# A change to a kernel

A Trainium2 kernel in Tile. Each change is traced through the code before it is run; then its result is given, and at the end why.

## The inputs

From the reference program:

~~~python
D_MODEL = 1024
BATCH = 1
SEQ = 512
DEPTH = 1
MEM_LEN = 256
POOL_WIDTH = D_MODEL // 2
POOL_WINDOWS = (2, 4, 8, 16)
POOL_GROUPS = len(POOL_WINDOWS)
POOL_GROUP_WIDTH = POOL_WIDTH // POOL_GROUPS
DIFF_HEADS = 4
DIFF_HEAD_DIM = 64
DIFF_V_DIM = 2 * DIFF_HEAD_DIM
Q_WIDTH = DIFF_HEADS * 2 * DIFF_HEAD_DIM
ATTN_WIDTH = DIFF_HEADS * DIFF_V_DIM
MIX_WIDTH = POOL_WIDTH + ATTN_WIDTH
IN_PROJ_WIDTH = POOL_WIDTH + 2 * Q_WIDTH + ATTN_WIDTH + MIX_WIDTH
Q_BLOCK = 128
ROPE_THETA = 10000.0
CROSS_HEADS = 4
CROSS_HEAD_DIM = D_MODEL // CROSS_HEADS
D_FF = 4 * D_MODEL
NORM_EPS = 1e-6
NEG_BIG = -1e30
kernel_name = "hybrid_pool_diffattn_gated_block"
_drawn_inputs = setup_inputs
def setup_inputs(seed: int = 0) -> dict:
    key = jax.random.key(seed)
    ks = jax.random.split(key, 24)
    f32 = jnp.float32
    def nrm(k, shape, scale):
        return jax.random.normal(k, shape, f32) * scale
    def gain(k, shape):
        return 1.0 + 0.02 * jax.random.normal(k, shape, f32)
    L = DEPTH
    return {
        "x": jax.random.normal(ks[0], (BATCH, SEQ, D_MODEL), f32),
        "mem": jax.random.normal(ks[1], (BATCH, MEM_LEN, D_MODEL), f32),
        "g_mix": gain(ks[2], (L, D_MODEL)),
        "w_in": nrm(ks[3], (L, D_MODEL, IN_PROJ_WIDTH), D_MODEL ** -0.5),
        "w_pool": nrm(ks[4], (L, POOL_GROUPS, POOL_GROUP_WIDTH, POOL_GROUP_WIDTH), POOL_GROUP_WIDTH ** -0.5),
        "pool_scale": gain(ks[5], (L, POOL_WIDTH)),
        "lambda_q1": nrm(ks[6], (L, DIFF_HEAD_DIM), 0.1),
        "lambda_k1": nrm(ks[7], (L, DIFF_HEAD_DIM), 0.1),
        "lambda_q2": nrm(ks[8], (L, DIFF_HEAD_DIM), 0.1),
        "lambda_k2": nrm(ks[9], (L, DIFF_HEAD_DIM), 0.1),
        "g_subln": gain(ks[10], (L, DIFF_V_DIM)),
        "w_out": nrm(ks[11], (L, MIX_WIDTH, D_MODEL), MIX_WIDTH ** -0.5),
        "g_cross": gain(ks[12], (L, D_MODEL)),
        "g_mem": gain(ks[13], (L, D_MODEL)),
        "w_cq": nrm(ks[14], (L, D_MODEL, D_MODEL), D_MODEL ** -0.5),
        "w_ckv": nrm(ks[15], (L, D_MODEL, 2 * D_MODEL), D_MODEL ** -0.5),
        "w_co": nrm(ks[16], (L, D_MODEL, D_MODEL), D_MODEL ** -0.5),
        "g_mlp": gain(ks[17], (L, D_MODEL)),
        "w_up": nrm(ks[18], (L, D_MODEL, D_FF), D_MODEL ** -0.5),
        "w_down": nrm(ks[19], (L, D_FF, D_MODEL), D_FF ** -0.5),
        "g_final": gain(ks[20], (D_MODEL,)),
    }
def setup_inputs(seed=0):
    import zlib
    import numpy as np
    out = dict(_drawn_inputs(seed))
    spreads = {}
    factors = {'g_mix': 4.334,
     'pool_scale': 8.0,
     'lambda_q1': 6.903,
     'lambda_k2': 8.0,
     'g_subln': 24.222,
     'g_cross': 8.0,
     'g_mem': 8.0,
     'g_mlp': 12.853,
     'g_final': 8.795}
    for name, (base, spread) in spreads.items():
        noise = np.random.default_rng([zlib.crc32(name.encode()), seed]).standard_normal(out[name].shape)
        drawn = base * np.exp(spread * noise) if base else spread * noise
        out[name] = jnp.asarray(drawn.astype(out[name].dtype))
    for name, factor in factors.items():
        out[name] = (out[name] * factor).astype(out[name].dtype)
    return out
~~~

## The kernel

This version passes the check below.

~~~python
import heapq
import math
from contextlib import ExitStack, nullcontext
import numpy as np
import concourse.bass as bass
import concourse.tile as tile
from concourse import mybir
from concourse._compat import with_exitstack
F32 = mybir.dt.float32
F32R = mybir.dt.float32r
AF = mybir.ActivationFunctionType
ALU = mybir.AluOpType
AX = mybir.AxisListType
P = 128
T = 512
D = 1024
KC = D // P
NT = T // P
M = 256
MT = M // P
FF = 4096
NG = FF // (P * KC)
H = 4
EPS = 1e-6
LAM_INIT = 0.8 - 0.6 * math.exp(-0.3 * 0)
WINDOWS = (2, 4, 8, 16)
PAD = 16
START, SPACE, SOFTMAX, ATTEND, FINISH, POOLING = 20, 6, 15, 3, 6, 23
MEMIN, EARLY, LATE = 16, [4, 5, 6, 0, 1], [2, 7, 3]
WARM = 8
ON_POOL = (1, 3, 5, 7), (1, 3, 5)
STAT1, STATM, TURN = 16, 20, 5
RIGHT_START, RIGHT_SPACE = 12, 10
CO_ORDER = 0, 4, 1, 5, 2, 6, 3, 7
PARTS = "A11", "A12", "A21", "A22"
ORDER = "A11", "A12", "s1", "s2", "s3", "A22", "s4"
FIRST_ORDER = "A11", "s1", "A12", "s2", "s3", "A22", "s4"
PLAN = "k0 q0 q1 k1 q2 q3 g4 k2 g5 g6 k3 g7 u0 u1 u2 u3 g0 g1 g2 g3"
G_MIX, G_CROSS, G_MEM, G_MLP, PSCALE, GSUB, LAMS = 0, 8, 16, 24, 32, 36, 37
NG_COL = LAMS
NVEC = 4 * 64
COS, SIN, MASK, RCNT = 0, 512, 1024, 1536
NCST = RCNT + 4 * PAD
@with_exitstack
def block_kernel(ctx: ExitStack, tc: tile.TileContext, x0g, xT, memT, wv, wm, wst, wcq, wdn, wckv, wpool, vecs, csts, idn, gfin, out):
    nc = tc.nc
    ctx.enter_context(tc.manual_schedule(engines={mybir.EngineType.PE}))
    pool = ctx.enter_context(tc.tile_pool(name="sb", bufs=1))
    early = ExitStack()
    apool = early.enter_context(tc.tile_pool(name="early", bufs=1))
    mid, late = {}, {}
    psum = ctx.enter_context(tc.tile_pool(name="ps", bufs=1, space=bass.MemoryType.PSUM))
    nc.scalar.add_instruction(
        mybir.InstLoadActFuncSet(
            name=nc.get_next_instruction_name(), act_func_set_id=6, ins=[], outs=[],
            engine=mybir.EngineType.Activation,
        )
    )
    uid = [0]
    def nm(s):
        uid[0] += 1
        return f"{s}_{uid[0]}"
    EARLY_TAGS = ("at", "gate", "padu", "pad", "cst")
    LATE_TAGS = ("mraw", "mhl", "sums", "few")
    MID_TAGS = ("mfac", "mraw")
    def sb(tag, shape, bufs, dt=F32):
        if tag in MID_TAGS and not late:
            return mid["pool"].tile(shape, dt, tag=tag, name=nm(tag), bufs=bufs)
        p = apool if tag in EARLY_TAGS else late["pool"] if tag in LATE_TAGS else pool
        return p.tile(shape, dt, tag=tag, name=nm(tag), bufs=bufs)
    def tmp(dt=F32):
        return sb("tmp", [P, T], 10, dt)
    def small(n=1):
        return sb("small", [P, 4], 24)[:, :n]
    def pair(tag, bufs):
        return sb(tag, [P, 2, T], bufs, F32R)
    def ps(tag, bufs):
        return psum.tile([P, T], F32, tag=tag, name=nm(tag), bufs=bufs)
    def acc():
        return ps("acc", 2)
    def f(ap):
        return ap.bitcast(F32)
    V = nc.vector
    G = nc.gpsimd
    WPOOL = ()
    ROPE_E, MERGE_E, MLO_E, ZLO_E = G, G, G, G
    S = nc.scalar
    def mm3(o, lh, ll, rh, rl, start, stop):
        nc.tensor.matmul(o, lh, rh, start=start, stop=False)
        nc.tensor.matmul(o, lh, rl, start=False, stop=False)
        nc.tensor.matmul(o, ll, rh, start=False, stop=stop)
    def split(hi, lo, src, eng=V):
        S.copy(hi, src)
        eng.tensor_tensor(lo, src, f(hi), op=ALU.subtract)
    home = sb("vx", [P, 608], 1)
    vx = home[:, :NG_COL + T]
    vec = vx[:, :NG_COL]
    cst = sb("cst", [P, NCST], 1)
    nc.sync.dma_start(vx, x0g)
    cos_r = cst[:, COS:COS + T]
    sin_r = cst[:, SIN:SIN + T]
    mask = cst[:, MASK:MASK + T]
    ident = sb("ident", [P, P], 1)
    idle = tmp(mybir.dt.bfloat16)
    V.memset(idle, 0.0)
    warm = ps("acc", 2)
    for j in range(WARM):
        nc.tensor.matmul(warm, idle[:, :P], idle, start=j == 0, stop=j == WARM - 1)
    eps = home[:, 560:561]
    V.memset(eps, EPS)
    one_f = sb("onef", [P, P], 1)
    V.memset(one_f, 1.0)
    ones = sb("ones", [P, P], 1, F32R)
    V.tensor_copy(ones, one_f)
    blocks = []
    def add(src):
        blocks.append(src)
        return len(blocks) - 1
    raw, ready = {}, {}
    def fetch(key, src, tag, bufs):
        if key not in raw:
            raw[key] = sb(tag, [P, D], bufs)
            nc.sync.dma_start(raw[key], src)
        return raw[key]
    def part(key, name):
        return (wcq if key[0] == "cq" else wst)[4 * key[1] + PARTS.index(name)]
    def load(i):
        if i >= len(blocks):
            return
        key = blocks[i]
        if isinstance(key, tuple):
            name, n = key[2], 3 if key[0] == "cq" else 5
            if name in ("s1", "s3"):
                first, then = ("A22", "A21") if name == "s1" else ("A21", "A11")
                if key not in raw:
                    r = fetch(key, part(key, first), "mraw", n)
                    nc.gpsimd.dma_start(r, part(key, then), accum_op=ALU.add)
            elif name in PARTS:
                fetch(key, part(key, name), "mraw" if name == "A11" else "wraw", n if name == "A11" else 3)
        elif i < 2 and i not in raw:
            r = raw[i] = sb("wraw", [P, D], 3)
            nc.sync.dma_start(r[:, :T], blocks[i][:, :T])
            load_x(2 * i + 1)
            nc.sync.dma_start(r[:, T:], blocks[i][:, T:])
        else:
            fetch(i, blocks[i], "wraw", 3)
    def combined(key):
        if key[2] in ("s2", "s4"):
            r = raw[key[:2] + ("s1",)]
            V.tensor_tensor(r, r, raw[key[:2] + ("A11" if key[2] == "s2" else "A12",)], op=ALU.add)
            return r
        return raw[key]
    def prep(i):
        if i >= len(blocks) or i in ready:
            return
        load(i)
        r = combined(blocks[i]) if isinstance(blocks[i], tuple) else raw[i]
        if i in SPARE:
            hi, lo = (sb("mix", [P, 2, T], 8, F32R).rearrange("p a t -> p (a t)") for _ in range(2))
        elif i >= FIRST_UP and (i - FIRST_UP + 4) % 5 > 2:
            hi = sb("mhl", [P, D], 4, F32R)
            lo = sb("mhl", [P, D], 4, F32R)
        else:
            hi = sb("whi", [P, D], 3, F32R)
            lo = sb("wlo", [P, D], 3, F32R)
        if i == 0:
            V.tensor_copy(hi[:, :T], r[:, :T])
            V.tensor_tensor(lo[:, :T], r[:, :T], f(hi[:, :T]), op=ALU.subtract)
            split(hi[:, T:], lo[:, T:], r[:, T:])
        elif i == 1:
            for c in (slice(T), slice(T, D)):
                split(hi[:, c], lo[:, c], r[:, c])
        else:
            split(hi, lo, r, G if i in WPOOL else V)
        ready[i] = (hi, lo)
    def weights(i):
        far = 4 if i >= FIRST_UP else 0
        for j in range(i, i + 4 + far):
            if j < FIRST_CQ or (mid if j < FIRST_UP else late):
                load(j)
        for j in range(i, i + 3 + far // 2):
            if j < FIRST_CQ or (mid if j < FIRST_UP else late):
                prep(j)
        return ready.pop(i)
    def rsqrt(dst, ssum, scale, v, l, by=None):
        V.tensor_scalar(v, ssum, scale, EPS, op0=ALU.mult, op1=ALU.add)
        S.activation(l, ssum, AF.Ln, bias=eps, scale=scale)
        S.activation(dst, l, AF.Exp, scale=-0.5)
        S.activation(l, dst, AF.Square)
        V.scalar_tensor_tensor(l, l, -0.5, v, op0=ALU.mult, op1=ALU.mult)
        if by is not None:
            by(dst)
        V.scalar_tensor_tensor(dst, l, 1.5, dst, op0=ALU.add, op1=ALU.mult)
    def split_sq(sq, w, eng=V):
        hi = tmp(F32R)[:, :w]
        lo = tmp(F32R)[:, :w]
        split(hi, lo, sq, eng)
        return hi, lo
    def bcast_sum(o, hi, lo):
        nc.tensor.matmul(o, ones, hi, start=True, stop=False)
        nc.tensor.matmul(o, ones, lo, start=False, stop=True)
    def rstd_full(sp, scratch, w=T):
        o = ps("tr", 2)[:, :w]
        bcast_sum(o, *sp)
        r = sb("rstd", [P, w], 1) if w == T else sb("mrstd", [P, w + 48], 1)[:, :w]
        rsqrt(r, o, 1.0 / D, scratch, tmp()[:, :w])
        return r
    def rstd_rows(sp, n):
        hi, lo = sp
        o = ps("tr", 2)
        for i in range(n):
            c = slice(i * P, (i + 1) * P)
            nc.tensor.matmul(o[:, 2 * i:2 * i + 2], hi[:, c], ones[:, :2], start=True, stop=False)
            nc.tensor.matmul(o[:, 2 * i:2 * i + 2], lo[:, c], ones[:, :2], start=False, stop=True)
        r = sb("rrow", [P, 16], 2)[:, :2 * n]
        rsqrt(r, o[:, :2 * n], 1.0 / D, sb("rscr", [P, 8], 4)[:, :2 * n], sb("rscr", [P, 8], 4)[:, :2 * n])
        return r
    def accumulate(ss, k, src, w=T):
        if k == 0:
            S.activation(ss, src, AF.Square)
        else:
            sq = tmp()[:, :w]
            S.activation(sq, src, AF.Square)
            V.tensor_tensor(ss, ss, sq, op=ALU.add)
    def scaled(hi, lo, src, g):
        S.activation(hi, src, AF.Copy, scale=g)
        V.scalar_tensor_tensor(lo, src, g, f(hi), op0=ALU.mult, op1=ALU.subtract)
    clock = [0]
    due = []
    def after(steps, fn, *args):
        heapq.heappush(due, (clock[0] + steps, uid[0], fn, args))
        uid[0] += 1
    def run_due():
        while due and due[0][0] <= clock[0]:
            _, _, fn, args = heapq.heappop(due)
            fn(*args)
    def tick(n=1):
        for _ in range(n):
            clock[0] += 1
            run_due()
    def flush():
        while due:
            clock[0] = max(clock[0], due[0][0])
            run_due()
    def tile_mm(o, w, rhs, ks=range(KC), first=True, last=True):
        ks = list(ks)
        for n, k in enumerate(ks):
            c = slice(k * P, (k + 1) * P)
            mm3(o, w[0][:, c], w[1][:, c], rhs[k][0], rhs[k][1],
                first and n == 0, last and n == len(ks) - 1)
            tick()
    WU, WQ, WK, WGATE, WOUT, WCO = 0, 4, 8, 12, 20, 28
    base = {"u": WU, "q": WQ, "k": WK, "g": WGATE}
    plan = [(e[0], int(e[1])) for e in
            PLAN.split()]
    where = {}
    for k in range(4):
        where["v", k] = add(wv[k])
    for kind, m in plan:
        where[kind, m] = add(wm[base[kind] + m])
    for m in range(KC):
        where["out", m] = add(wm[WOUT + m])
    for m in range(KC):
        where["mk", m] = add(wckv[m])
    for half in range(2):
        for k in range(4):
            where["mv", half, k] = add(wckv[KC + 4 * half + k])
    FIRST_CQ = len(blocks)
    for n in range(2):
        for name in ORDER:
            where["cq", n, name] = add(("cq", n, name))
    for m in CO_ORDER:
        where["co", m] = add(wm[WCO + m])
    FIRST_UP = len(blocks)
    for g in range(NG):
        for n in (2 * g, 2 * g + 1):
            for name in FIRST_ORDER if n == 0 else ORDER:
                where["up", n, name] = add(("up", n, name))
        for m in range(KC):
            where["dn", g, m] = add(wdn[KC * g + m])
    SPARE = [where["dn", NG - 1, m] for m in (4, 6, 7)]
    def W(*key):
        return weights(where[key])
    xr = {0: vx[:, NG_COL:]}
    xg = {}
    ss = sb("ss", [P, T], 1)
    st = {}
    def load_x(k):
        xr[k] = tmp()
        nc.sync.dma_start(xr[k], xT[:, k, :])
    def x_in(k):
        pr = pair("xg", 8)
        scaled(pr[:, 0, :], pr[:, 1, :], xr[k], vec[:, G_MIX + k:G_MIX + k + 1])
        xg[k] = (pr[:, 0, :], pr[:, 1, :])
    load(0)
    x_in(0)
    prep(0)
    x_in(1)
    load_x(2)
    load(1)
    for k in range(4, KC):
        load_x(k)
        if k % 2:
            load(k // 2)
    nc.sync.dma_start(cst, csts)
    nc.sync.dma_start(ident, idn)
    def lambdas():
        lvec = tmp()[:, :NVEC]
        nc.gpsimd.dma_start(lvec, vecs)
        few = sb("lam", [P, 16], 1)
        lam, lsum, gsub = few[:, :4], few[:, 4:8], few[:, 8:9]
        for j in range(2):
            b = 128 * j
            V.tensor_tensor(lvec[:, b:b + 64], lvec[:, b:b + 64], lvec[:, b + 64:b + 128], op=ALU.mult)
            V.tensor_reduce(lsum[:, j:j + 1], lvec[:, b:b + 64], axis=AX.X, op=ALU.add)
            S.activation(lam[:, j:j + 1], lsum[:, j:j + 1], AF.Exp)
        V.tensor_tensor(lam[:, 2:3], lam[:, 0:1], lam[:, 1:2], op=ALU.subtract)
        V.tensor_scalar(lam[:, 3:4], lam[:, 2:3], LAM_INIT, None, op0=ALU.add)
        V.tensor_scalar(gsub, vec[:, GSUB:GSUB + 1], 1.0 - LAM_INIT, None, op0=ALU.mult)
        st["lam"], st["gsub"] = lam[:, 3:4], gsub
    def v_proj():
        o = [ps("sc", 3), ps("sc", 3), ps("sc", 3), ps("av", 1)]
        tbs = [slice(i * P, (i + 1) * P) for i in range(NT)]
        for b in range(4):
            wh, wl = W("v", b)
            for kk in range(2):
                k = 2 * b + kk
                if k not in xg:
                    x_in(k)
                c = slice(kk * T, (kk + 1) * T)
                for i, tb in enumerate(tbs):
                    nc.tensor.matmul(o[i], xg[k][0][:, tb], wh[:, c], start=k == 0, stop=False)
                for i, tb in enumerate(tbs):
                    nc.tensor.matmul(o[i], xg[k][1][:, tb], wh[:, c], start=False, stop=False)
                for i, tb in enumerate(tbs):
                    nc.tensor.matmul(o[i], xg[k][0][:, tb], wl[:, c], start=False, stop=k == KC - 1)
                accumulate(ss, k, xr[k])
        sp = split_sq(ss, T)
        def stats():
            r = rstd_full(sp, ss)
            st["rstd"] = r
            rr = rstd_rows(sp, NT)
            V.tensor_tensor(cos_r, cos_r, r, op=ALU.mult)
            V.tensor_tensor(sin_r, sin_r, r, op=ALU.mult)
            vs = []
            for i in range(NT):
                vh = sb("vr", [P, T], 8, F32R)
                vl = sb("vr", [P, T], 8, F32R)
                scaled(vh, vl, o[i], rr[:, 2 * i:2 * i + 1])
                vs.append((vh, vl))
            st["v"] = vs
            lambdas()
        after(3, stats)
    def qk_proj(which, h):
        o = acc()
        tile_mm(o, W(which, h), xg)
        a, b = tmp(), tmp()
        for j in range(4):
            S.copy(b[32 * (j ^ 1):32 * (j ^ 1) + 32, :], o[32 * j:32 * j + 32, :])
        V.tensor_tensor(a, o, cos_r, op=ALU.mult)
        ROPE_E.tensor_tensor(b, b, sin_r, op=ALU.mult)
        nc.gpsimd.tensor_tensor(a, a, b, op=ALU.add)
        s = pair("s", 6)
        top, bot = slice(0, 64), slice(64, 128)
        S.copy(s[top, 0, :], a[top, :])
        V.tensor_tensor(s[bot, 0, :], a[top, :], f(s[top, 0, :]), op=ALU.subtract)
        S.copy(s[bot, 1, :], a[bot, :])
        V.tensor_tensor(s[top, 1, :], a[bot, :], f(s[bot, 1, :]), op=ALU.subtract)
        st[which, h] = s
        if which == "k":
            z = pair("s", 6)
            nc.sync.dma_start(f(z[top, :, :]), f(s[bot, :, :]))
            nc.sync.dma_start(f(z[bot, :, :]), f(s[top, :, :]))
            st["z", h] = z
    def scores(h, i):
        q, k, z = st["q", h], st["k", h], st["z", h]
        n = P * (i + 1)
        tb = slice(i * P, (i + 1) * P)
        es, sm = [], small(2)
        for c in range(2):
            o = ps("sc", 3)
            nc.tensor.matmul(o[:, :n], q[:, c, tb], k[:, c, :n], start=True, stop=False)
            nc.tensor.matmul(o[:, :n], q[:, c, tb], z[:, c, :n], start=False, stop=True)
            e, mn = tmp(), small()
            with tc.high_priority():
                V.tensor_tensor_reduce(e[:, :n], o[:, :n], mask[:, T - n:], -0.125, 3.0e38,
                                       ALU.add, ALU.min, mn)
                S.activation(e[:, :n], e[:, :n], AF.Exp, bias=mn, scale=-1.0, accum_out=sm[:, c:c + 1])
            es.append(e)
        V.reciprocal(sm, sm)
        V.tensor_tensor(sm[:, 1:2], sm[:, 1:2], st["lam"], op=ALU.mult)
        S.activation(es[1][:, :n], es[1][:, :n], AF.Copy, scale=sm[:, 1:2])
        V.scalar_tensor_tensor(es[0][:, :n], es[0][:, :n], sm[:, 0:1], es[1][:, :n],
                               op0=ALU.mult, op1=ALU.subtract)
        after(SOFTMAX, flip, h, i, es[0])
    def flip(h, i, a):
        if i == 0:
            st["at", h] = (sb("at", [P, NT, T], 2, F32R), sb("at", [P, NT, T], 2, F32R))
        at = st["at", h]
        n = P * (i + 1)
        tr = ps("tr", 2)
        for b in range(i + 1):
            nc.tensor.transpose(tr[:, b * P:(b + 1) * P], a[:, b * P:(b + 1) * P], ident)
        src = tr[:, :n].rearrange("p (b t) -> p b t", t=P)
        split(at[0][:, :i + 1, i * P:(i + 1) * P], at[1][:, :i + 1, i * P:(i + 1) * P], src)
        if i == NT - 1:
            after(ATTEND, attend, h)
    def attend(h):
        at = st["at", h]
        o = ps("av", 1)
        e = slice(h * P, (h + 1) * P)
        for b in range(NT):
            vh, vl = st["v"][b]
            mm3(o[:, b * P:], vh[:, e], vl[:, e], at[0][:, b, b * P:], at[1][:, b, b * P:],
                b == 0, b == NT - 1)
        sq = tmp()
        S.activation(sq, o, AF.Square)
        sp = split_sq(sq, T)
        def finish():
            s = ps("tr", 2)
            bcast_sum(s, *sp)
            y = tmp()
            rsqrt(y, s, 1.0 / P, sq, tmp(),
                  lambda r: V.scalar_tensor_tensor(r, o, st["gsub"], r, op0=ALU.mult, op1=ALU.mult))
            merge(4 + h, y)
        after(FINISH, finish)
    gate, mixed, pooled = {}, {}, {}
    def gate_proj(m):
        o = acc()
        tile_mm(o, W("g", m), xg)
        g = sb("gate", [P, T], 3)
        V.tensor_tensor(g, o, st["rstd"], op=ALU.mult)
        t = tmp()
        S.activation(t, g, AF.Abs)
        S.activation(t, t, AF.Exp, scale=-1.0)
        S.activation(t, t, AF.Ln, bias=one_f[:, 0:1])
        V.scalar_tensor_tensor(g, g, 0.0, t, op0=ALU.min, op1=ALU.subtract)
        S.activation(g, g, AF.Exp)
        gate[m] = g
        if m in pooled:
            merge(m, pooled[m])
    def merge(m, y):
        eng = MERGE_E if m < 4 else V
        eng.tensor_tensor(y, y, gate.pop(m), op=ALU.mult)
        pr = pair("mix", 8)
        split(pr[:, 0, :], pr[:, 1, :], y, MLO_E if m < 4 else V)
        mixed[m] = (pr[:, 0, :], pr[:, 1, :])
    def pool_weights():
        r = sb("wraw", [P, D], 3)[:, :T]
        nc.sync.dma_start(r, wpool)
        p = pair("s", 6)
        split(p[:, 0, :], p[:, 1, :], r)
        st["wp"] = p
    def u_proj(g):
        if g == 0:
            pool_weights()
        w = WINDOWS[g]
        o = acc()
        tile_mm(o, W("u", g), xg)
        u = sb("padu", [P, PAD + T], 2)
        V.memset(u[:, :PAD], 0.0)
        V.tensor_tensor(u[:, PAD:], o, st["rstd"], op=ALU.mult)
        cur, step = u, 1
        while step < w:
            nxt = sb("pad", [P, PAD + T], 2)
            V.memset(nxt[:, :PAD], 0.0)
            nc.gpsimd.tensor_tensor(nxt[:, PAD:], cur[:, PAD:], cur[:, PAD - step:PAD + T - step], op=ALU.add)
            cur, step = nxt, 2 * step
        z = tmp()
        V.scalar_tensor_tensor(z[:, PAD:], cur[:, 2 * PAD:], 1.0 / w, u[:, 2 * PAD:],
                               op0=ALU.mult, op1=ALU.subtract)
        V.tensor_tensor(z[:, :PAD], cur[:, PAD:2 * PAD], cst[:, RCNT + PAD * g:RCNT + PAD * (g + 1)], op=ALU.mult)
        V.tensor_tensor(z[:, :PAD], z[:, :PAD], u[:, PAD:2 * PAD], op=ALU.subtract)
        sp = split_sq(z, T, ZLO_E)
        after(POOLING, pool_mix, g, sp)
    def pool_mix(g, sp):
        y = ps("tr", 2)
        c = slice(g * P, (g + 1) * P)
        mm3(y, st["wp"][:, 0, c], st["wp"][:, 1, c], sp[0], sp[1], True, True)
        if g % 2 == 0:
            st["pooled"] = sb("s", [P, 2, T], 6)
        t = st["pooled"][:, g % 2, :]
        S.activation(t, y, AF.Copy, scale=vec[:, PSCALE + g:PSCALE + g + 1])
        pooled[g] = t
        if g in gate:
            merge(g, t)
    v_proj()
    tiles = {"q": lambda m: qk_proj("q", m), "k": lambda m: qk_proj("k", m), "g": gate_proj, "u": u_proj}
    for n, (kind, m) in enumerate(plan):
        if n == 2:
            for j in range(H * NT):
                after(START + SPACE * j, scores, j // NT, j % NT)
        tiles[kind](m)
    res = {}
    def residual(m, o):
        t = res[m]
        V.tensor_tensor(t, o, t, op=ALU.add)
    def projection(key, rhs, early, late, done, between=None, order=range(KC)):
        held = []
        for m in order[:3]:
            w = W(key, m)
            o = ps("sc", 3)
            tile_mm(o, w, rhs, early, True, False)
            held.append((o, w))
        if between:
            between()
        for m, (o, w) in zip(order, held):
            tile_mm(o, w, rhs, late, False, True)
            done(m, o)
        for m in order[3:]:
            o = acc()
            tile_mm(o, W(key, m), rhs, early + late)
            done(m, o)
    def mem_in():
        mg = {}
        sm = sb("ssm", [P, M], 1)
        for k2 in range(KC // 2):
            t = st["mem"][k2 // 2][:, k2 % 2 * T:(k2 % 2 + 1) * T]
            pr = pair("s", 6)
            for kk in range(2):
                k = 2 * k2 + kk
                c = slice(kk * M, (kk + 1) * M)
                scaled(pr[:, 0, c], pr[:, 1, c], t[:, c], vec[:, G_MEM + k:G_MEM + k + 1])
                accumulate(sm, k, t[:, c], M)
                mg[k] = (pr[:, 0, c], pr[:, 1, c])
        st["mg"] = mg
        sp = split_sq(sm, M)
        def stats():
            st["mrstd"] = rstd_full(sp, sm, M)
            st["mrow"] = rstd_rows(sp, MT)
        after(STATM, stats)
    def mem_k(m):
        o = acc()[:, :M]
        tile_mm(o, W("mk", m), st["mg"])
        t = tmp()[:, :M]
        V.tensor_tensor(t, o, st["mrstd"], op=ALU.mult)
        if m % 2 == 0:
            st["mkp"] = pair("mix", 8)
        p, c = st["mkp"], slice((m % 2) * M, (m % 2 + 1) * M)
        split(p[:, 0, c], p[:, 1, c], t)
        st["mk", m] = (p[:, 0, c], p[:, 1, c])
    def mem_v(half):
        o = [acc(), acc()] if half else [ps("sc", 3), ps("sc", 3)]
        for b in range(4):
            wh, wl = W("mv", half, b)
            for kk in range(2):
                k = 2 * b + kk
                c = slice(kk * T, (kk + 1) * T)
                for i in range(MT):
                    tb = slice(i * P, (i + 1) * P)
                    mm3(o[i], st["mg"][k][0][:, tb], st["mg"][k][1][:, tb], wh[:, c], wl[:, c],
                        k == 0, k == KC - 1)
                    tick()
        for i in range(MT):
            p = pair("mix", 8)
            scaled(p[:, 0, :], p[:, 1, :], o[i], st["mrow"][:, 2 * i:2 * i + 1])
            st["mv", half, i] = (p[:, 0, :], p[:, 1, :])
    A, B = slice(0, M), slice(M, T)
    class Right(dict):
        def __init__(self, col, tag, bufs, tag2, bufs2):
            super().__init__((n, {}) for n in ("B11", "T1", "B21", "B22", "T2", "T3", "T4"))
            self.col, self.pair, self.pair2 = col, (tag, bufs), (tag2, bufs2)
            self.kept, self.half, self.rest = {}, None, []
        def parts(self, name, k, pr, c):
            self[name][k] = (pr[:, 0, c], pr[:, 1, c])
        def gain(self, m):
            return vec[:, self.col + m:self.col + m + 1]
        def add(self, m):
            k, t, g = m % 4, res[m], self.gain(m)
            x = tmp()
            pr = pair(*self.pair)
            if m < 4:
                S.activation(x, t, AF.Copy, scale=g)
                V.tensor_tensor(x[:, B], x[:, A], x[:, B], op=ALU.subtract)
                self.kept[k] = x[:, B]
                split(pr[:, 0, :], pr[:, 1, :], x)
                self.parts("B11", k, pr, A)
                self.parts("T1", k, pr, B)
                return
            S.activation(x, t, AF.Copy, scale=g)
            b12 = tmp()[:, :M]
            S.activation(b12, res[k][:, B], AF.Copy, scale=self.gain(k))
            y = tmp()
            V.scalar_tensor_tensor(y[:, A], x[:, B], -1.0, self.kept[k], op0=ALU.mult, op1=ALU.subtract)
            V.tensor_tensor(y[:, B], x[:, B], b12, op=ALU.subtract)
            p2 = pair(*self.pair2)
            split(p2[:, 0, :], p2[:, 1, :], y)
            self.parts("T2", k, p2, A)
            self.parts("T3", k, p2, B)
            self.parts("B21", k, pr, A)
            self.parts("B22", k, pr, B)
            if m < KC - 1:
                self.finish(k, x, y, pr)
            else:
                self.rest.append((k, x, y, pr))
        def finish(self, k, x, y, pr):
            split(pr[:, 0, :], pr[:, 1, :], x)
            V.scalar_tensor_tensor(y[:, A], y[:, A], -1.0, x[:, A], op0=ALU.mult, op1=ALU.subtract)
            if k % 2 == 0:
                self.half = pair(*self.pair2)
            c = slice(k % 2 * M, k % 2 * M + M)
            split(self.half[:, 0, c], self.half[:, 1, c], y[:, A])
            self.parts("T4", k, self.half, c)
        def last(self):
            for r in self.rest:
                self.finish(*r)
    ss1 = sb("ss", [P, T], 1)
    rcross = Right(G_CROSS, "xg", 8, "mfac", 6)
    def done_out(m, o):
        residual(m, o)
        accumulate(ss1, m, res[m])
    middle = ExitStack()
    def settle():
        flush()
        early.close()
        mid["pool"] = middle.enter_context(tc.tile_pool(name="mid", bufs=1))
        for m in range(KC):
            res[m] = sb("vr", [P, T], 8)
            nc.sync.dma_start(res[m], xT[:, m, :])
        st["mem"] = [sb("mraw", [P, D], 3) for _ in range(2)]
        for j, t in enumerate(st["mem"]):
            nc.sync.dma_start(t, memT[:, 4 * j:4 * j + 4, :])
        after(MEMIN, mem_in)
    projection("out", mixed, EARLY, LATE, done_out, settle)
    sp1 = split_sq(ss1, T)
    def stats1():
        r = rstd_rows(sp1, NT)
        st["r1"] = [r[:, 2 * i:2 * i + 1] for i in range(NT)]
        V.tensor_scalar(r, r, 1.0 / 16.0, None, op0=ALU.mult)
    after(STAT1, stats1)
    cross_o = {}
    def cross_scores(h, tag, bufs):
        es = []
        for j in range(NT // 2):
            o = ps(tag, bufs)
            for b in range(2):
                i = 2 * j + b
                tb = slice(i * P, (i + 1) * P)
                for c in range(2):
                    q, k = st["cq", 2 * h + c], st["mk", 2 * h + c]
                    mm3(o[:, b * M:(b + 1) * M], q[0][:, tb], q[1][:, tb], k[0], k[1], c == 0, c == 1)
            mx, sm = small(2), small(2)
            V.tensor_reduce(mx, o.rearrange("p (b m) -> p b m", b=2), axis=AX.X, op=ALU.max, negate=True)
            e = tmp()
            for b in range(2):
                c, r = slice(b * M, (b + 1) * M), st["r1"][2 * j + b]
                V.tensor_tensor(mx[:, b:b + 1], mx[:, b:b + 1], r, op=ALU.mult)
                S.activation(e[:, c], o[:, c], AF.Exp, bias=mx[:, b:b + 1], scale=r, accum_out=sm[:, b:b + 1])
            V.reciprocal(sm, sm)
            for b in range(2):
                c = slice(b * M, (b + 1) * M)
                V.tensor_scalar(e[:, c], e[:, c], sm[:, b:b + 1], None, op0=ALU.mult)
            es.append(e)
        st["p", h] = es
    def cross_transpose(h):
        pt = pair("mfac", 6), pair("mfac", 6)
        for j, e in enumerate(st["p", h]):
            tr = ps("tr", 2)
            for c in range(MT):
                for b in range(2):
                    nc.tensor.transpose(tr[:, (2 * c + b) * P:(2 * c + b + 1) * P],
                                        e[:, b * M + c * P:b * M + (c + 1) * P], ident)
            src = tr.rearrange("p (c t) -> p c t", c=MT)
            split(pt[0][:, :, j * M:(j + 1) * M], pt[1][:, :, j * M:(j + 1) * M], src)
        st["pt", h] = pt
    def cross_out(h):
        pt = st["pt", h]
        for dc in range(2):
            o = ps("av", 1) if (h, dc) in ((0, 0), (3, 1)) else acc()
            m = 2 * h + dc
            c = slice((m % 4) * P, (m % 4) * P + P)
            for i in range(MT):
                vh, vl = st["mv", m // 4, i]
                mm3(o, vh[:, c], vl[:, c], pt[0][:, i, :], pt[1][:, i, :], i == 0, i == MT - 1)
            pr = pair("xg", 8)
            split(pr[:, 0, :], pr[:, 1, :], o)
            cross_o[m] = (pr[:, 0, :], pr[:, 1, :])
    for m in range(KC):
        after(RIGHT_START + RIGHT_SPACE * m, rcross.add, m)
    after(RIGHT_START + RIGHT_SPACE * KC, rcross.last)
    for m in range(KC):
        mem_k(m)
    mem_v(0)
    mem_v(1)
    def seven(key, n, order, factors, finish):
        u, five = {}, None
        def plus(new, o, old):
            if new not in u:
                u[new] = tmp()
            V.tensor_tensor(u[new], o, u[old], op=ALU.add)
        for name in order:
            o = ps("sc", 3)
            block_product(W(key, n, name), factors[RIGHT[name]], o)
            if name == "A11":
                u["P1"] = tmp()
                S.copy(u["P1"], o)
            elif name == "s2":
                plus("U2", o, "P1")
            elif name == "s1":
                five = o
            elif name == "s3":
                plus("U3", o, "U2")
                plus("C22", five, "U3")
                u["U4"] = u["U2"]
                plus("U4", five, "U2")
                finish("22", u["C22"], -1.0)
            elif name == "A12":
                plus("C11", o, "P1")
                finish("11", u["C11"], 1.0)
            elif name == "A22":
                u["C21"] = u["U3"]
                plus("C21", o, "U3")
                finish("21", u["C21"], -1.0)
            elif name == "s4":
                u["C12"] = u["U4"]
                plus("C12", o, "U4")
                finish("12", u["C12"], 1.0)
    def two(t):
        return t.rearrange("p (j t) -> p j t", j=2)
    RIGHT = {"A11": "B11", "s2": "T2", "s1": "T1", "s3": "T3", "A12": "B21", "A22": "T4", "s4": "B22"}
    def block_product(w, rhs, o):
        for i in range(2):
            for k in range(4):
                e = slice((4 * i + k) * P, (4 * i + k + 1) * P)
                mm3(o[:, i * M:(i + 1) * M], w[0][:, e], w[1][:, e], *rhs[k], k == 0, k == 3)
                if k % 2:
                    tick()
    def quads(tag, bufs, store, j0):
        x, y = ((pair(tag, bufs), pair(tag, bufs)) for _ in range(2))
        for i in range(2):
            store(j0 + i, (x[0][:, i, :], x[1][:, i, :]))
            store(j0 + 2 + i, (y[0][:, i, :], y[1][:, i, :]))
        return {c: (q[0][:, :, h], q[1][:, :, h])
                for c, q, h in (("11", x, A), ("12", x, B), ("21", y, A), ("22", y, B))}
    def cross_query(n):
        def store(m, p):
            st["cq", m] = p
        q = quads("s", 6, store, 4 * n)
        def finish(c, t, sign):
            hi, lo = q[c]
            t = two(t)
            if sign > 0:
                split(hi, lo, t)
            else:
                S.activation(hi, t, AF.Copy, scale=sign)
                V.scalar_tensor_tensor(lo, t, sign, f(hi), op0=ALU.mult, op1=ALU.subtract)
        seven("cq", n, ORDER, rcross, finish)
    cross_query(0)
    after(2, cross_scores, 1, "acc", 2)
    after(7, cross_scores, 0, "acc", 2)
    after(23, cross_transpose, 1)
    after(26, cross_transpose, 0)
    cross_query(1)
    flush()
    cross_scores(3, "sc", 3)
    cross_out(1)
    cross_scores(2, "sc", 3)
    cross_transpose(3)
    cross_out(0)
    cross_out(3)
    after(2, cross_transpose, 2)
    after(7, cross_out, 2)
    right = Right(G_MLP, "mix", 8, "s", 6)
    def done_co(m, o):
        with tc.high_priority() if m in CO_ORDER[-2:] else nullcontext():
            residual(m, o)
            right.add(m)
        if m == KC - 1:
            right.last()
    def renew():
        flush()
        middle.close()
        late["pool"] = ctx.enter_context(tc.tile_pool(name="late", bufs=1))
    projection("co", cross_o, [0, 1, 2, 3, 6, 7], [4, 5], done_co, renew, CO_ORDER)
    sums = sb("sums", [P, 24], 1)
    rows = {}
    def square_sum(t, i, col):
        S.activation(tmp(), rows[t, i], AF.Square, accum_out=sums[:, col:col + 1])
    def turn(i, t):
        o = ps("tr", 2) if t % 2 else acc()
        for j in range(4):
            nc.tensor.transpose(o[:, j * P:(j + 1) * P], res[4 * i + j][:, t * P:(t + 1) * P], ident)
        rows[t, i] = sb("vr", [P, T], 8)
        S.copy(rows[t, i], o)
        square_sum(t, i, NT * i + t)
        if i and t == NT - 1:
            v = sums[:, :NT]
            V.tensor_tensor(v, v, sums[:, NT:2 * NT], op=ALU.add)
            V.tensor_scalar(v, v, 1.0 / D, EPS, op0=ALU.mult, op1=ALU.add)
            V.reciprocal(sums[:, 2 * NT:3 * NT], v)
    for i in range(2):
        for t in range(NT):
            after(TURN + NT * i + t, turn, i, t)
    def gather(t, i, o):
        y = rows[t, i]
        V.scalar_tensor_tensor(y, o, sums[:, 2 * NT + t:2 * NT + t + 1], y, op0=ALU.mult, op1=ALU.add)
    gf = []
    def norm(t):
        few = sb("few", [P, 8], 4)
        x, v, l, r = (few[:, j:j + 1] for j in range(4))
        c = 3 * NT + 2 * t
        V.tensor_tensor(x, sums[:, c:c + 1], sums[:, c + 1:c + 2], op=ALU.add)
        V.tensor_scalar(v, x, 1.0 / D, EPS, op0=ALU.mult, op1=ALU.add)
        S.activation(l, v, AF.Ln)
        S.activation(r, l, AF.Exp, scale=-0.5)
        V.tensor_tensor(l, r, r, op=ALU.mult)
        V.scalar_tensor_tensor(l, l, -0.5, v, op0=ALU.mult, op1=ALU.mult)
        V.scalar_tensor_tensor(r, l, 1.5, r, op0=ALU.add, op1=ALU.mult)
        for i in range(2):
            y = rows[t, i]
            if i:
                V.scalar_tensor_tensor(y, y, r, gf[0][:, T:], op0=ALU.mult, op1=ALU.mult)
            else:
                S.activation(y, y, AF.Copy, scale=r)
            queue = nc.scalar if t == NT - 1 and i == 0 else nc.sync
            queue.dma_start(out[t * P:(t + 1) * P, i * T:(i + 1) * T], y)
    def up_set(n, act, j0):
        q = quads("xg", 8, act.__setitem__, j0)
        def finish(c, t, sign):
            hi, lo = q[c]
            t = two(t)
            S.activation(t, t, AF.Relu, scale=sign)
            S.activation(t, t, AF.Square)
            split(hi, lo, t)
        seven("up", n, FIRST_ORDER if n == 0 else ORDER, right, finish)
    def down_part(o, t, act, ks, wt, first, last):
        for kk, k in enumerate(ks):
            e, c = slice(kk * T, (kk + 1) * T), slice(t * P, (t + 1) * P)
            mm3(o, act[k][0][:, c], act[k][1][:, c], wt[0][:, e], wt[1][:, e], first and kk == 0, last and kk == 1)
            tick()
    def down(g, act):
        for i in range(2):
            ws = []
            for h in range(2):
                o = [ps("tr", 2) if h else acc() for _ in range(2)]
                for b in range(4):
                    if not h:
                        ws.append(W("dn", g, 4 * i + b))
                    for t in range(2):
                        down_part(o[t], 2 * h + t, act, (2 * b, 2 * b + 1), ws[b], b == 0, b == 3)
                for t in range(2):
                    gather(2 * h + t, i, o[t])
    def last_down(g, act):
        gf.append(sb("mraw", [P, D], 5))
        nc.sync.dma_start(gf[0], gfin)
        ws = {}
        for h in range(2):
            for i in range(2):
                o = [ps("tr", 2) if i else acc() for _ in range(2)]
                steps = [(b, t) for b in range(4) for t in range(2)]
                if h and i:
                    steps = [(b, t) for t in range(2) for b in range(4)]
                for b, t in steps:
                    if (i, b) not in ws:
                        ws[i, b] = W("dn", g, 4 * i + b)
                    down_part(o[t], 2 * h + t, act, (2 * b, 2 * b + 1), ws[i, b], b == 0, b == 3)
                    if b == 3:
                        r = 2 * h + t
                        with tc.high_priority():
                            gather(r, i, o[t])
                            square_sum(r, i, 3 * NT + 2 * r + i)
                            if i:
                                norm(r)
                            else:
                                V.tensor_tensor(rows[r, 0], rows[r, 0], gf[0][:, :T], op=ALU.mult)
    for g in range(NG):
        act = {}
        for n in (2 * g, 2 * g + 1):
            up_set(n, act, 4 * (n % 2))
        (last_down if g == NG - 1 else down)(g, act)
    flush()
def _mtiles(w):
    k, n = w.shape
    return w.reshape(k // P, P, n // P, P).transpose(2, 1, 0, 3).reshape(n // P, P, k)
def _ntiles(w):
    k, n = w.shape
    return (w.reshape(k // (2 * P), 2, P, n // T, T).transpose(3, 0, 2, 1, 4)
            .reshape(-1, P, 2 * T))
def _constants():
    c = np.zeros((P, NCST), np.float32)
    e = -np.arange(0, 64, 2, dtype=np.float32) / np.float32(64)
    inv = (10000.0 ** e.astype(np.float64)).astype(np.float32)
    ang = np.arange(T, dtype=np.float32)[:, None] * inv[None, :]
    cos, sin = np.cos(ang).T, np.sin(ang).T
    for j in range(4):
        c[32 * j:32 * j + 32, COS:COS + T] = cos
        c[32 * j:32 * j + 32, SIN:SIN + T] = sin if j % 2 else -sin
    q, k = np.arange(P)[:, None], np.arange(P)[None, :]
    c[:, MASK + T - P:MASK + T] = np.where(k > q, np.float32(-1e30), np.float32(0))
    for g, w in enumerate(WINDOWS):
        cnt = np.minimum(np.arange(PAD) + 1, w).astype(np.float32)
        c[:, RCNT + PAD * g:RCNT + PAD * (g + 1)] = np.float32(1) / cnt
    return c
def _layout(i):
    w_in = i["w_in"][0]
    col = lambda a: a.reshape(-1, P).T
    wm = np.concatenate(
        [_mtiles(w_in[:, :1536]), _mtiles(w_in[:, 2048:]), _mtiles(i["w_out"][0]),
         _mtiles(i["w_co"][0])])
    wst = (i["w_up"][0].reshape(2, 4, P, NG, 2, 2, 2, P).transpose(3, 4, 5, 0, 2, 6, 1, 7)
           .reshape(NG * 8, P, D))
    wcq = (i["w_cq"][0].reshape(2, 4, P, 2, 2, 2, P).transpose(3, 4, 0, 2, 5, 1, 6)
           .reshape(8, P, D))
    wdn = (i["w_down"][0].reshape(NG, 4, 2, P, 2, T).transpose(0, 4, 1, 3, 2, 5)
           .reshape(NG * KC, P, D))
    wckv = np.concatenate([_mtiles(i["w_ckv"][0][:, :D]), _ntiles(i["w_ckv"][0][:, D:])])
    lams = np.concatenate([i[n][0] for n in ("lambda_q1", "lambda_k1", "lambda_q2", "lambda_k2")])
    xT = i["x"][0].reshape(T, KC, P).transpose(2, 1, 0)
    gains = [col(i[n]) for n in ("g_mix", "g_cross", "g_mem", "g_mlp", "pool_scale", "g_subln")]
    return {
        "x0g": np.concatenate(gains + [xT[:, 0, :]], axis=1),
        "xT": xT,
        "memT": i["mem"][0].reshape(M, KC, P).transpose(2, 1, 0),
        "wv": _ntiles(w_in[:, 1536:2048]),
        "wm": wm,
        "wst": wst,
        "wcq": wcq,
        "wdn": wdn,
        "wckv": wckv,
        "wpool": i["w_pool"][0].transpose(1, 0, 2).reshape(P, T),
        "vecs": np.broadcast_to(lams, (P, NVEC)),
        "csts": _constants(),
        "idn": np.eye(P, dtype=np.float32),
        "gfin": np.broadcast_to(i["g_final"], (P, D)),
    }
def kernel(**inputs):
    import concourse.bacc as bacc
    from concourse.bass_utils import run_bass_kernel_spmd
    arrays = {n: np.ascontiguousarray(a) for n, a in
              _layout({k: np.asarray(v) for k, v in inputs.items()}).items()}
    nc = bacc.Bacc("TRN2", target_bir_lowering=False, num_devices=1)
    args = [nc.dram_tensor(n, a.shape, mybir.dt.from_np(a.dtype), kind="ExternalInput").ap()
            for n, a in arrays.items()]
    args.append(nc.dram_tensor("out", (T, D), F32, kind="ExternalOutput").ap())
    with tile.TileContext(nc, schedule_with_timeline_sim=True) as tc:
        block_kernel(tc, *args)
    r = run_bass_kernel_spmd(nc, [arrays], core_ids=[0])
    return np.ascontiguousarray(r.results[0]["out"].reshape(1, T, D))
~~~

## The check

Each version is built for the chip and then run in the instruction-level simulator with its race detector on. The run must end, and the outputs must be finite and agree with the reference within bounds. A version can fail by a data race, a semaphore race, a deadlock, NaN or inf, wrong values, a read of memory that it has not written, or a refusal by the build. The simulator fills memory that was never written with NaN and refuses most reads of bytes that still belong to an earlier tile. Tile gives a tile its slot at its first write; tiles of one tag take their slots in the order in which the code first writes them, while other ready work may be reordered; a deadlock over slots is found when the kernel is built.

## Change 1, to the kernel above

~~~diff
--- before.py
+++ after.py
@@ -34,6 +34,8 @@
 CO_ORDER = 0, 4, 1, 5, 2, 6, 3, 7
 PARTS = "A11", "A12", "A21", "A22"
 ORDER = "A11", "A12", "s1", "s2", "s3", "A22", "s4"
+CHAIN_ORDER = "A11", "s3", "s2", "A12", "s1", "A22", "s4"
+CHAIN_LIST = "A11", "s3", "s1", "s2", "A12", "A22", "s4"
 FIRST_ORDER = "A11", "s1", "A12", "s2", "s3", "A22", "s4"
 PLAN = "k0 q0 q1 k1 q2 q3 g4 k2 g5 g6 k3 g7 u0 u1 u2 u3 g0 g1 g2 g3"
 G_MIX, G_CROSS, G_MEM, G_MLP, PSCALE, GSUB, LAMS = 0, 8, 16, 24, 32, 36, 37
@@ -85,10 +87,10 @@
     WPOOL = ()
     ROPE_E, MERGE_E, MLO_E, ZLO_E = G, G, G, G
     S = nc.scalar
-    def mm3(o, lh, ll, rh, rl, start, stop):
-        nc.tensor.matmul(o, lh, rh, start=start, stop=False)
-        nc.tensor.matmul(o, lh, rl, start=False, stop=False)
-        nc.tensor.matmul(o, ll, rh, start=False, stop=stop)
+    def mm3(o, lh, ll, rh, rl, start, stop, free=False):
+        nc.tensor.matmul(o, lh, rh, start=start, stop=False, skip_group_check=free)
+        nc.tensor.matmul(o, lh, rl, start=False, stop=False, skip_group_check=free)
+        nc.tensor.matmul(o, ll, rh, start=False, stop=stop, skip_group_check=free)
     def split(hi, lo, src, eng=V):
         S.copy(hi, src)
         eng.tensor_tensor(lo, src, f(hi), op=ALU.subtract)
@@ -116,7 +118,7 @@
     def add(src):
         blocks.append(src)
         return len(blocks) - 1
-    raw, ready = {}, {}
+    raw, ready, made = {}, {}, set()
     def fetch(key, src, tag, bufs):
         if key not in raw:
             raw[key] = sb(tag, [P, D], bufs)
@@ -151,8 +153,9 @@
             return r
         return raw[key]
     def prep(i):
-        if i >= len(blocks) or i in ready:
+        if i >= len(blocks) or i in made:
             return
+        made.add(i)
         load(i)
         r = combined(blocks[i]) if isinstance(blocks[i], tuple) else raw[i]
         if i in SPARE:
@@ -178,7 +181,7 @@
         for j in range(i, i + 4 + far):
             if j < FIRST_CQ or (mid if j < FIRST_UP else late):
                 load(j)
-        for j in range(i, i + 3 + far // 2):
+        for j in range(i, i + 3 + far // 4):
             if j < FIRST_CQ or (mid if j < FIRST_UP else late):
                 prep(j)
         return ready.pop(i)
@@ -274,7 +277,7 @@
     FIRST_UP = len(blocks)
     for g in range(NG):
         for n in (2 * g, 2 * g + 1):
-            for name in FIRST_ORDER if n == 0 else ORDER:
+            for name in FIRST_ORDER if n == 0 else CHAIN_LIST:
                 where["up", n, name] = add(("up", n, name))
         for m in range(KC):
             where["dn", g, m] = add(wdn[KC * g + m])
@@ -682,14 +685,14 @@
         mem_k(m)
     mem_v(0)
     mem_v(1)
-    def seven(key, n, order, factors, finish):
+    def seven(key, n, order, factors, finish, bank={}):
         u, five = {}, None
         def plus(new, o, old):
             if new not in u:
                 u[new] = tmp()
             V.tensor_tensor(u[new], o, u[old], op=ALU.add)
         for name in order:
-            o = ps("sc", 3)
+            o = bank.get(name) or ps("sc", 3)
             block_product(W(key, n, name), factors[RIGHT[name]], o)
             if name == "A11":
                 u["P1"] = tmp()
@@ -715,14 +718,16 @@
                 u["C12"] = u["U4"]
                 plus("C12", o, "U4")
                 finish("12", u["C12"], 1.0)
+    own = []
     def two(t):
         return t.rearrange("p (j t) -> p j t", j=2)
     RIGHT = {"A11": "B11", "s2": "T2", "s1": "T1", "s3": "T3", "A12": "B21", "A22": "T4", "s4": "B22"}
-    def block_product(w, rhs, o):
+    def block_product(w, rhs, o, onto=False):
         for i in range(2):
             for k in range(4):
                 e = slice((4 * i + k) * P, (4 * i + k + 1) * P)
-                mm3(o[:, i * M:(i + 1) * M], w[0][:, e], w[1][:, e], *rhs[k], k == 0, k == 3)
+                mm3(o[:, i * M:(i + 1) * M], w[0][:, e], w[1][:, e], *rhs[k],
+                    not onto and i == 0 and k == 0, i == 1 and k == 3, True)
                 if k % 2:
                     tick()
     def quads(tag, bufs, store, j0):
@@ -772,12 +777,13 @@
         middle.close()
         late["pool"] = ctx.enter_context(tc.tile_pool(name="late", bufs=1))
     projection("co", cross_o, [0, 1, 2, 3, 6, 7], [4, 5], done_co, renew, CO_ORDER)
+    own.extend(acc() for _ in range(2))
     sums = sb("sums", [P, 24], 1)
     rows = {}
     def square_sum(t, i, col):
         S.activation(tmp(), rows[t, i], AF.Square, accum_out=sums[:, col:col + 1])
     def turn(i, t):
-        o = ps("tr", 2) if t % 2 else acc()
+        o = ps("tr", 2)
         for j in range(4):
             nc.tensor.transpose(o[:, j * P:(j + 1) * P], res[4 * i + j][:, t * P:(t + 1) * P], ident)
         rows[t, i] = sb("vr", [P, T], 8)
@@ -814,15 +820,40 @@
                 S.activation(y, y, AF.Copy, scale=r)
             queue = nc.scalar if t == NT - 1 and i == 0 else nc.sync
             queue.dma_start(out[t * P:(t + 1) * P, i * T:(i + 1) * T], y)
+    def chained(key, n, factors, finish):
+        x, y, w = ps("sc", 3), own[n % 2], ps("sc", 3)
+        u, seven = tmp(), tmp()
+        for name in CHAIN_ORDER:
+            o = x if name in ("A11", "A12") else w if name in ("s3", "A22") else y
+            block_product(W(key, n, name), factors[RIGHT[name]], o, name in ("s2", "A12", "s1", "A22", "s4"))
+            if name == "A11":
+                S.copy(y, x)
+            elif name == "s3":
+                S.copy(seven, w)
+            elif name == "s2":
+                S.copy(u, y)
+            elif name == "A12":
+                finish("11", x, 1.0)
+            elif name == "s1":
+                V.tensor_tensor(seven, y, seven, op=ALU.add)
+                finish("22", seven, -1.0)
+            elif name == "A22":
+                V.tensor_tensor(u, w, u, op=ALU.add)
+                finish("21", u, -1.0)
+            elif name == "s4":
+                finish("12", y, 1.0)
     def up_set(n, act, j0):
         q = quads("xg", 8, act.__setitem__, j0)
         def finish(c, t, sign):
             hi, lo = q[c]
-            t = two(t)
-            S.activation(t, t, AF.Relu, scale=sign)
-            S.activation(t, t, AF.Square)
-            split(hi, lo, t)
-        seven("up", n, FIRST_ORDER if n == 0 else ORDER, right, finish)
+            r = two(tmp())
+            S.activation(r, two(t), AF.Relu, scale=sign)
+            S.activation(r, r, AF.Square)
+            split(hi, lo, r)
+        if n:
+            chained("up", n, right, finish)
+        else:
+            seven("up", n, FIRST_ORDER, right, finish, {"A11": own[1], "s2": own[0]})
     def down_part(o, t, act, ks, wt, first, last):
         for kk, k in enumerate(ks):
             e, c = slice(kk * T, (kk + 1) * T), slice(t * P, (t + 1) * P)
@@ -832,7 +863,7 @@
         for i in range(2):
             ws = []
             for h in range(2):
-                o = [ps("tr", 2) if h else acc() for _ in range(2)]
+                o = [ps("tr", 2) if h else ps("sc", 3) for _ in range(2)]
                 for b in range(4):
                     if not h:
                         ws.append(W("dn", g, 4 * i + b))
@@ -846,7 +877,7 @@
         ws = {}
         for h in range(2):
             for i in range(2):
-                o = [ps("tr", 2) if i else acc() for _ in range(2)]
+                o = [ps("tr", 2) if i else ps("sc", 3) for _ in range(2)]
                 steps = [(b, t) for b in range(4) for t in range(2)]
                 if h and i:
                     steps = [(b, t) for t in range(2) for b in range(4)]
~~~

### Trace

1. The diff, hunk by hunk.
 - Two new orders: `CHAIN_ORDER` (use) and `CHAIN_LIST` (block list).
 - `mm3` gains `free`, passed as `skip_group_check`.
 - `made` replaces `ready` as the guard in `prep`.
 - Prep lookahead for up/down blocks falls from `far // 2` to `far // 4`, so blocks i..i+3.
 - Sets n ≥ 1 are listed by `CHAIN_LIST`.
 - `seven` gains `bank`; `block_product` gains `onto` and starts only at i=0, k=0.
 - `own` takes two `acc` tiles.
 - `turn` uses only `tr`; `down` and `last_down` use `sc` in place of `acc`.
 - New `chained`; `finish` in `up_set` writes a fresh `tmp`; set 0 gets `{"A11": own[1], "s2": own[0]}`.

2. Algebra. Old values: U2 = P1+s2·T2, U4 = U2+s1·T1, U3 = U2+s3·T3, C22 = s1·T1+U3, C21 = A22·T4+U3, C12 = U4+s4·B22, C11 = P1+A12·B21. In `chained`: x=P1, y=P1; w = s3·T3, `seven` = w. After s2, y = U2 and u = U2. After A12, x = C11. After s1, y = U4 and `seven` = U4+s3·T3 = C22. After A22, w = s3·T3+A22·T4 and u = w+U2 = C21. After s4, y = C12. Signs are 11:+, 22:−, 21:−, 12:+, as before. The four results agree.

3. Does the single start in `block_product` leave the second half right? The first matmul with start clears the written bits of the whole 2 KiB bank over all four quadrants. Columns 0:256 then get their bits set. At i=1, k=0, start is false and the bits of columns 256:512 are clear, so it overwrites and sets them; the remaining matmuls add. This holds in `cross_query` too, where every `o` is a fresh `sc` tile and `onto` is false.

4. Can `S.copy(y, x)` seed an accumulation? The Trainium skill's PSUM page says ScalarE writes neither set nor clear the bits, and that a matmul without first_mm adds only where the bit is already set. So own[1] and own[0] need full-bank bits. Set 0 writes A11 into own[1] and s2 into own[0], both with `onto` false, both halves: all 512 columns set in all quadrants. Set 1 has y = own[1], set 2 own[0], set 3 own[1], up to set 7. No start ever lands in those banks afterwards, since `onto` is true for s2, s1 and s4, the only products going to y. The seed therefore survives.

5. Could another tile take an `acc` bank in between? After `own.extend(...)`, uses of `acc()` are sought: `turn` now has `ps("tr", 2)`, `down` and `last_down` have `ps("sc", 3)`, and `projection` and the cross steps are finished. Both own tiles are accessed until sets 6 and 7, so each keeps its slot from its first write. Set 0 first writes own[1], then own[0]; both wait only on the last `done_co` readers. No third `acc` tile exists to starve.

6. x and w: A11 starts x, A12 adds onto x with bits set. s3 starts w, A22 adds onto w. `S.copy(y, x)` and `S.copy(seven, w)` read before those later writes; Tile orders a WAR on a tracked tile, and PE keeps code order.

7. Blocks out of order. Indices from b: A11 0, s3 1, s1 2, s2 3, A12 4, A22 5, s4 6. Use: 0, 1, 3, 4, 2, 5, 6. W(b) preps b..b+3, W(b+1) up to b+4, W(b+3) up to b+6, W(b+4) up to b+7. Then W(b+2) walks b+2..b+5, where b+3 and b+4 are popped; the old guard would prepare them again, but `i in made` returns. `ready.pop(b+2)` finds the entry made earlier. For index 0 and 1 of the whole list, `made` acts as `ready` did.

8. In-place sums. s2 is `r = raw[s1]; r += A11`, s4 is the same tile plus A12. Preps run in index order: s1 split first, then s2, then s4. A12 is loaded at index 4, before s4 at 6. s3 loads A21 and accumulates A11 in its own raw tile. Each `raw` key exists before its read, and W(b+2) reloads nothing because `fetch` and the s1/s3 branch test `raw`.

9. Do the weight slots cycle? With j = i−FIRST_UP, residues 4 and 0 mod 5 use `mhl` (four slots, two pairs), 1, 2, 3 use `whi`/`wlo` (three). Any five consecutive blocks fit. At W(b+3) the unconsumed ones are b+2..b+6, five. At W(b+4), b+7 has the residue of b+2, still held. If b+2 has residue 3, b+3 is `mhl`, and `whi` holds b+2, b+5, b+6: b+7 waits. If residue 0, `mhl` holds b+2 and b+6: it waits as well. The next PE work is A12 (b+4, ready), then s1 (b+2, ready), which frees the slot. Nothing needed by them is first written behind b+7 in that tag. The wait ends.

10. Raw slots. `mraw` (5) carries A11, s3, s1 per set; s3 goes free after prep 1, A11 after prep 3, s1 after prep 6. The sixth, the next set's s1, waits only for preps whose raws are loaded. `wraw` (3) carries A12, A22, then the next; A12 is freed by s4's prep, b+6, whose slot was shown reachable in step 9. In the last group dn0 has j=80: residues give dn0 and dn5 `mhl`, dn1..3 `whi`, dn4, 6, 7 `mix`, so all eight kept blocks fit, and `right`'s factors in `mix` are dead by then.

11. `sc` slots: `chained` needs two of three, x freed at finish 11. Set 0 holds s1 until s3 with A12 between: three at most. `down` takes two per i, freed by `gather`. `tr`: eight turns fall due by tick 12 after projection, inside set 0's 28 ticks, before any `down`. `tmp` peaks near u, `seven` and a few r plus scratch, below ten.

12. Operand rules. `V.tensor_tensor(seven, y, seven)` and `(u, w, u)` have one PSUM input each. PSUM writes by ScalarE are fp32. No GpSimd instruction gets PSUM. `two(t)` on x or y gives [128,2,256], matching r and hi. ScalarE reading x while PE writes y concerns different banks; within one tile Tile serialises the bank. `xg` quads still wait only on earlier matmuls, those of the `co` projection or of `down`.

13. `bank.get(name) or ps(...)` relies on a tile being truthy, and `skip_group_check` on the builder's keyword; the printed lines do not show either, and the Trainium skill does not say. Neither printed line contradicts them.

14. Weighing: no certain fault was met. The riskiest access is the accumulation of s2 onto a ScalarE-seeded `own` bank; it is closed by `seven("up", n, FIRST_ORDER, right, finish, {"A11": own[1], "s2": own[0]})`, which sets every bit first. The forecast is a pass, with residual risk in slot waits and the unseen keyword.

Verdict before the run: it passes the check (chance of passing: 85 in 100).

### Result

The version deadlocked.

~~~text
DeadlockException: Deadlock detected!
Tile mraw_962_4547 (needed by I-4548, InstDMACopy from kernel.py::125) is waiting for a slot of tag 'mraw' of pool 'late' (bufs=5); all of that tag's slots are held by mraw_831_3839, mraw_862_3937, mraw_869_3975, mraw_885_4043, mraw_959_4529.
Tile vr_873_3993 (needed by I-3994, InstTensorCopy from kernel.py::790) is waiting for a slot of tag 'vr' of pool 'sb' (bufs=8); all of that tag's slots are held by vr_461_1893, vr_462_1895, vr_463_1897, vr_464_1899, vr_465_1901, vr_466_1903, vr_467_1905, vr_468_1907.
Tile whi_902_4121 (needed by I-4123, InstTensorCopy from kernel.py::95) is waiting for a slot of tag 'whi' of pool 'sb' (bufs=3); all of that tag's slots are held by whi_838_3880, whi_863_3939, whi_865_3944.
Tile mhl_918_4230 (needed by I-4232, InstTensorCopy from kernel.py::95) is waiting for a slot of tag 'mhl' of pool 'late' (bufs=4); all of that tag's slots are held by mhl_870_3978, mhl_871_3979, mhl_886_4046, mhl_887_4047.
Tile tr_878_4018 (needed by I-4019, InstMatmult from kernel.py::788) is waiting for a slot of tag 'tr' of pool 'ps' (bufs=2); all of that tag's slots are held by tr_872_3988, tr_875_4003.
Tile wraw_932_4304 (needed by I-4305, InstDMACopy from kernel.py::125) is waiting for a slot of tag 'wraw' of pool 'sb' (bufs=3); all of that tag's slots are held by wraw_906_4152, wraw_913_4193, wraw_929_4272.
If the tiles on a line above must be live at the same time, raise bufs= for their tag or give some of them another tag.
  line 966, in kernel: with tile.TileContext(nc, schedule_with_timeline_sim=True) as tc:
~~~

## Trying a fix

The `vr` line has all eight slots held by `vr_461` to `vr_468`, the `res` tiles. The waiting `vr_873` is the first `rows` tile, written by `S.copy(rows[t, i], o)`. A turn transposes one column block of four `res` tiles, so `res[0]` to `res[3]` are free only after all four turns of `i == 0`. The `tr` line shows two banks, `tr_872` and `tr_875`, filled and not copied out, and a third turn waiting for `tr_878`. Copy waits for the third and fourth turn, and those wait for the copy. The change set this off with `o = ps("tr", 2)`, replacing two `tr` and two `acc` banks. The other lines likely follow from the stalled PE order. One repair is to supply four banks. `av` is idle, and `own[0]` is unused until `s2`; more `vr` slots would cost SBUF instead.

~~~diff
--- before.py
+++ after.py
@@ -784,5 +784,5 @@
         S.activation(tmp(), rows[t, i], AF.Square, accum_out=sums[:, col:col + 1])
     def turn(i, t):
-        o = ps("tr", 2)
+        o = own[0] if t == 2 else ps("av", 1) if t == 3 else ps("tr", 2)
         for j in range(4):
             nc.tensor.transpose(o[:, j * P:(j + 1) * P], res[4 * i + j][:, t * P:(t + 1) * P], ident)
~~~

Four turns now fill two `tr` banks, `own[0]` and `av` before any `vr` slot is needed, which frees four `res` tiles. The same banks serve `i == 1` after their copies. All turns fall due by tick 12, and `s2` starts `own[0]` afresh behind them, setting every bit again. `av` was last read in `cross_out`. The remaining risk is a later slot wait in the chained sets, or a fault in the seeded sums, hidden so far; the recount of weight slots finds none. Chance of passing: 85 in 100.

The patched version passed the check.

The run confirms that four banks for the turns clear the cycle, and that the seeded sums and chained sets pass this check; the patched version was not run on a chip. The patch cures the fault and keeps the whole change. It gives up some freedom: `s2` of set 0 now waits for turn 2's last copy out of `own[0]`. No other printed place needs the same mend.

## Why change 1 failed

The deciding rule comes from the code and the message: four outputs must be held before the first copy can get a slot, and two banks were given. PE keeps its written order, so nothing can step past a blocked transpose. The passing kernel's `o = ps("tr", 2) if t % 2 else acc()` gave two `acc` and two `tr`, exactly four.

On a chip. The build stops while the instructions are being ordered, so no program exists and nothing reaches a chip.

The trace in hindsight. Step 11 went wrong: "`tr`: eight turns fall due by tick 12 after projection, inside set 0's 28 ticks, before any `down`." The tick count is right, but it assumed that each turn's copy could drain its bank at once. It never asked where `rows[t, i] = sb("vr", [P, T], 8)` gets its slot. `settle` writes eight `res` tiles under `vr` with bufs 8, and turns t = 0 to 3 all read `res[4 * i + j]`. That shows the need for four PSUM tiles before the run.

Step 5 met the same edit and used it only to show that no third `acc` tile exists "to starve". It did not ask what the turns lost when `own` kept both banks. Step 14's "no certain fault was met" reports a search that had missed this one. The seeding argument of step 4 concerns a later part that the failing build never completed. The patched version keeps that seeding with set 0 as the primer, and it passed. Its turns do write `own[0]`, but before `s2` starts that bank afresh.

To carry over. When a change takes PSUM buffers away from a step that copies into a tag whose slots are full, count how many outputs must be held before the first source tile in that tag has had its last read. Do it per slot-holder, not per tick.
